# A change to a kernel

A Trainium2 kernel in raw Bass. Each change is traced through the code before it is run; then its result is given, and at the end why.

## The inputs

From the reference program:

~~~python
D_MODEL = 1024
BATCH = 1
SEQ = 2048
DEPTH = 2
DEC_BATCH = 1
DEC_SEQ = 64
PAST_LEN = 2048
F32 = jnp.float32
CHUNK = 64
Q_BLOCK = 128
EPS = 1e-6
N_EVEN = (DEPTH + 1) // 2
N_ODD = DEPTH // 2
H_A = 4
DK_A = 128
DV_A = 128
CONV_W = 4
H_B = 8
Q_LORA = 384
KV_LORA = 256
D_NOPE = 64
D_ROPE = 32
DV_B = 64
ROPE_THETA = 10000.0
H_C = 8
DK_C = 128
DV_C = 128
W_A = H_A * DV_A
W_B = H_B * DV_B
W_C = H_C * DV_C
QKV_A = H_A * (2 * DK_A + DV_A)
IN_E_SPLITS = (QKV_A, H_A, H_A, W_A, Q_LORA, KV_LORA + D_ROPE, W_B)
IN_E = QKV_A + 2 * H_A + W_A + Q_LORA + KV_LORA + D_ROPE + W_B
IN_O = 2 * H_C * DK_C + 2 * W_C
kernel_name = 'hybrid_streaming_gdn_mla_hgrn2_step'
_drawn_inputs = setup_inputs
def setup_inputs(seed: int = 0) -> dict:
    key = jax.random.key(seed)
    ks = jax.random.split(key, 32)
    D = D_MODEL
    def nrm(k, shape, s):
        return jax.random.normal(k, shape, F32) * s
    dt0 = jnp.exp(jax.random.uniform(ks[16], (N_EVEN, H_A), F32, math.log(1e-3), math.log(1e-1)))
    return {
        'x_prompt': nrm(ks[0], (BATCH, SEQ, D), 1.0),
        'x_sample': nrm(ks[1], (DEC_BATCH, DEC_SEQ, D), 1.0),
        'c_prompt': nrm(ks[2], (BATCH, D), 1.0),
        'c_sample': nrm(ks[3], (DEC_BATCH, D), 1.0),
        'cache_ckv': nrm(ks[4], (N_EVEN, DEC_BATCH, PAST_LEN, KV_LORA), 1.0),
        'cache_kr': nrm(ks[5], (N_EVEN, DEC_BATCH, PAST_LEN, D_ROPE), 1.0),
        'state_delta': nrm(ks[6], (N_EVEN, DEC_BATCH, H_A, DK_A, DV_A), 0.1),
        'state_conv': nrm(ks[7], (N_EVEN, DEC_BATCH, CONV_W - 1, QKV_A), 1.0),
        'state_hgrn': nrm(ks[8], (N_ODD, DEC_BATCH, H_C, DK_C, DV_C), 0.1),
        'w_ada': nrm(ks[9], (DEPTH, D, 3 * D), 0.5 * D ** -0.5),
        'b_ada': nrm(ks[10], (DEPTH, 3 * D), 0.01),
        'g_pre': 1.0 + nrm(ks[11], (DEPTH, D), 0.01),
        'g_post': 1.0 + nrm(ks[12], (DEPTH, D), 0.01),
        'w_in_e': nrm(ks[13], (N_EVEN, D, IN_E), D ** -0.5),
        'conv_w': nrm(ks[14], (N_EVEN, CONV_W, QKV_A), CONV_W ** -0.5),
        'a_log': jnp.log(jax.random.uniform(ks[15], (N_EVEN, H_A), F32, 1.0, 16.0)),
        'dt_bias': dt0 + jnp.log(-jnp.expm1(-dt0)),
        'g_norm_a': 1.0 + nrm(ks[17], (N_EVEN, DV_A), 0.01),
        'g_q': 1.0 + nrm(ks[18], (N_EVEN, Q_LORA), 0.01),
        'w_uq': nrm(ks[19], (N_EVEN, Q_LORA, H_B * (D_NOPE + D_ROPE)), Q_LORA ** -0.5),
        'g_kv': 1.0 + nrm(ks[20], (N_EVEN, KV_LORA), 0.01),
        'w_ukv': nrm(ks[21], (N_EVEN, KV_LORA, H_B * (D_NOPE + DV_B)), KV_LORA ** -0.5),
        'w_out_e': nrm(ks[22], (N_EVEN, W_A + W_B, D), (W_A + W_B) ** -0.5),
        'w_in_o': nrm(ks[23], (N_ODD, D, IN_O), D ** -0.5),
        'lb_logits': nrm(ks[24], (DEPTH, H_C * DK_C), 0.1),
        'g_norm_c': 1.0 + nrm(ks[25], (N_ODD, DV_C), 0.01),
        'w_out_o': nrm(ks[26], (N_ODD, W_C, D), W_C ** -0.5),
    }
def setup_inputs(seed=0):
    import zlib
    import numpy as np
    out = dict(_drawn_inputs(seed))
    spreads = {}
    factors = {'cache_ckv': 4.759,
     'cache_kr': 8.0,
     'state_hgrn': 33.696,
     'g_pre': 3.876,
     'g_post': 147.438,
     'g_norm_a': 200.0,
     'g_q': 48.417,
     'g_kv': 32.091,
     'g_norm_c': 200.0,
     'a_log': 2.97}
    for name, (base, spread) in spreads.items():
        noise = np.random.default_rng([zlib.crc32(name.encode()), seed]).standard_normal(out[name].shape)
        drawn = base * np.exp(spread * noise) if base else spread * noise
        out[name] = __import__('jax').numpy.asarray(drawn.astype(out[name].dtype))
    for name, factor in factors.items():
        out[name] = (out[name] * factor).astype(out[name].dtype)
    return out
~~~

## The kernel

This version passes the check below. Parts that the changes do not touch are left out, as marked.

~~~python
from contextlib import ExitStack
import concourse.bass as bass
from concourse import mybir
F32 = mybir.dt.float32
I32 = mybir.dt.int32
ALU = mybir.AluOpType
ACT = mybir.ActivationFunctionType
AX = mybir.AxisListType.X
P = 128
D = 1024
KD = D // P
SEQ = 2048
NT = SEQ // P
TILES = NT + 1
SAMPLE = NT
DEC = 64
CH = 64
PAST = 2048
EPS = 1e-6
HA, DK = 4, 128
QKV = 3 * HA * DK
NCT = QKV // P
HB, NOPE, ROPE, DV = 8, 64, 32, 64
HQ = NOPE + ROPE
QL, KL = 384, 256
# ... lines 26 to 33 left out
class Links:
    def __init__(self, eng, sem, per, tile):
        self.eng, self.sem, self.per, self.k = eng, sem, per, 0
        self.base = tile * per
    def did(self, ins):
        ins.then_inc(self.sem, 1)
        self.k += 1
        return self.k
    def need(self, k):
        self.eng.wait_ge(self.sem, self.base + k)
    def link(self, ins):
        self.need(self.did(ins))
    def end(self):
        assert self.k == self.per, self.k
def stage(nc, ctx):
    def sb(name, shape, dt=F32):
        return ctx.enter_context(nc.sbuf_tensor(name, shape, dt))
# ... lines 51 to 53 left out
    def sem(name):
        sems.append(nc.alloc_semaphore(name))
        return sems[-1]
# ... lines 57 to 77 left out
def last(t):
    return isinstance(t, int) and t == SAMPLE
def cond(t):
    return 1 if last(t) else 0
def modulation(nc, io, keep, w_even, even_in):
    with ExitStack() as ctx:
        sb, ps, sem = stage(nc, ctx)
# ... lines 85 to 87 left out
        rows = sb("rows", [2, 3 * D])
# ... lines 89 to 99 left out
        rows_out, turned = sem("m_rows_out"), sem("m_turned")
        silu = sem("m_silu")
        used = sem("m_used")
        link = sem("m_link")
# ... lines 104 to 165 left out
        def _(dve):
            ln = Links(dve, link, 11, 0)
# ... lines 168 to 231 left out
    S = {n: sem(f"{tag}_{n}") for n in ("x_ms", "x_rs", "xn", "xT", "hT_a", "hT_v")}
    S["x_in"] = [sem(f"{tag}_x_in0"), sem(f"{tag}_x_in1")]
    return S
def in_even(nc, io, keep, scr, w, w_in):
    with ExitStack() as ctx:
        sb, ps, sem = stage(nc, ctx)
# ... lines 238 to 240 left out
        xp = sb("a_xp", [P, NCT, P + 3])
# ... lines 242 to 245 left out
        kv = sb("a_kv", [P, KL + ROPE])
# ... lines 247 to 251 left out
        cw = sb("a_cw", [P, 4, NCT])
# ... lines 253 to 258 left out
        xps = [ps("a_x0"), ps("a_x1")]
        bank = [ps(f"a_p{i}") for i in range(6)]
        S = norm_sems(sem, "a")
        cs_in = [sem("a_cs_in0"), sem("a_cs_in1")]
        stored = [sem("a_stored0"), sem("a_stored1")]
# ... lines 264 to 269 stand in the diff
        block = ctx.enter_context(nc.Block())
        STORES = 6
        OUTS = 6
        @block.sync
        def _(sp):
            def load(t, p):
                if last(t):
                    sp.dma_start(xt[0:DEC, p, :], io["x_sample"][0]).then_inc(S["x_in"][p], 16)
# ... lines 278 to 281 left out
            sp.dma_start(gq[:, :], io["g_q"][0:1, :].to_broadcast([P, QL])).then_inc(const_in, 16)
            sp.dma_start(gkv[:, :], io["g_kv"][0:1, :].to_broadcast([P, KL])).then_inc(const_in, 16)
            for j in range(4):
                sp.dma_start(cw[:, j, :], io["conv_w"][0, j].rearrange("(c p) -> p c", p=P), allow_slow_non_contiguous=True).then_inc(const_in, 16)
            def step(t, p, i):
# ... lines 287 to 292 left out
                sp.wait_ge(act_out, (t + 1) * OUTS)
# ... lines 294 to 305 left out
            for p in range(2):
                sp.wait_ge(stored[p], (TILES + 1 - p) // 2 * STORES * 16)
        @block.gpsimd
        def _(pool):
            def conv_rows(dst, at, cols):
                for j in range(3):
                    pool.dma_start(dst[0, 0, j].rearrange("(c p) -> p c", p=P), xp[:, :, at + j], allow_slow_non_contiguous=True).then_inc(cols, 16)
            def step(t, p, i):
                if isinstance(t, int) and t == NT - 1:
                    pool_norm(pool, t + 1)
                    pool.wait_ge(act_out, t * OUTS + 3)
                    conv_rows(io["p_conv"], P, hist_out)
                    pool.wait_ge(hist, NT)
# ... lines 319 to 333 stand in the diff
                act.wait_ge(hist, t)
                if last(t):
                    act.wait_ge(hist_out, 3 * 16)
                for g in range(3):
                    act.wait_ge(proj, t * 7 + g + 1)
# ... lines 339 to 344 stand in the diff
                act.activation(z[:, p, 0:504], bank[3][:, 8:512], ACT.Silu).then_inc(act_out, 1)
                act.wait_ge(proj, t * 7 + 5)
# ... lines 347 to 352 stand in the diff
                act.activation(z[:, p, 512:1024], bank[0][:, :], ACT.Silu).then_inc(act_out, 1)
            act.wait_ge(S["xT"], 1)
            act_hT(act, 0, 0)
            tiles_of(act, step)
        @block.tensor
        def _(pe):
            def step(t, p, i):
                pe.wait_ge(S["hT_a"], t + 1)
                pe.wait_ge(S["hT_v"], t + 1)
                pe.wait_ge(act_out, t * OUTS)
# ... lines 363 to 366 left out
                                           hT[:, p, k, :], start=k == 0, stop=k == KD - 1)
                    mm.then_inc(proj, 1)
                if not last(t):
# ... lines 370 to 375 stand in the diff
                        pe.wait_ge(act_out, t * OUTS + 1)
                    for k in range(KD):
                        mm = pe.matmul(dst[:, 0:b - a], hT[:, p, k, :], w[:, k, a:b], start=k == 0, stop=k == KD - 1)
# ... lines 379 to 383 left out
        def _(dve):
            def step(t, p, i):
                ln = Links(dve, link, 6, t)
                if not last(t):
                    dve_norm(dve, t + 1, 1 - p, i + p)
                dve.wait_ge(act_out, t * OUTS + 3)
# ... lines 390 to 423 left out
            dve.wait_ge(const_in, 6 * 16)
# ... lines 425 to 434 left out
def delta(nc, io, keep, scr):
    H = HA
    FIRST, LAST = (0, 1, 2), (3, 4)
    with ExitStack() as ctx:
        sb, ps, sem = stage(nc, ctx)
        sc = sb("d_sc", [P, 4, 3 * H, P])
        za = sb("d_za", [P, 2, H, P])
        gcB = sb("d_gcB", [P, 4, H, P])
# ... lines 443 to 449 stand in the diff
        EB, Dm, Em = sb("d_EB", [P, 4, H, P]), sb("d_Dm", [P, H, P]), sb("d_Em", [P, H, P])
        vb, kb, kd, qe, A, MT = (sb(f"d_{n}", [P, 4, H, P]) for n in ("vb", "kb", "kd", "qe", "A", "MT"))
        M, T0, U0, XI = sb("d_M", [P, H, P]), sb("d_T0", [P, H, P]), sb("d_U0", [P, H, P]), sb("d_XI", [P, 5, H, P])
        T, U = sb("d_T", [P, 2, H, P]), sb("d_U", [P, 2, H, P])
        wT, u, vn = sb("d_wT", [P, H, P]), sb("d_u", [P, H, P]), sb("d_vn", [P, H, P])
        St, o, oj = sb("d_S", [P, H, P]), sb("d_o", [P, H, P]), sb("d_oj", [P, H, P])
# ... lines 456 to 468 stand in the diff
        heads = lambda b: b[:, :].rearrange("p (h t) -> p h t", h=H)
        state = lambda ap: ap.rearrange("h d e -> d h e")
        over_tiles = lambda ap: ap.unsqueeze(1).to_broadcast([P, TILES, H])
        every = lambda ap: ap.rearrange("p t h -> p (t h)")
        valid = lambda t: 0 <= t < TILES
        STEPS = range(-3, TILES)
        @block.sync
        def _(sp):
            def load_qkv(t):
                sp.dma_start(sc[:, t % 4, :, :], scr["qkv"][t]).then_inc(q_in[t % 4], 16)
            def load_g(t):
                rows = scr["gc"][t * H:(t + 1) * H, :].rearrange("h t -> (h t)").unsqueeze(0).to_broadcast([P, H * P])
                sp.dma_start(flat(gcB[:, t % 4, :, :]), rows).then_inc(g_in[t % 4], 16)
# ... lines 482 to 498 stand in the diff
                    sp.wait_ge(R["qkvT"], t + 4)
                    load_qkv(t + 7)
                    sp.wait_ge(R["ex"], t + 4)
# ... lines 502 to 504 left out
                if valid(t + 2):
                    sp.wait_ge(R["og"], t + 1)
                    load_z(t + 2)
                if t == NT - 1:
                    sp.wait_ge(R["S"], 2 * NT)
                    sp.dma_start(state(io["p_delta"][0, 0]), St[:, :, :]).then_inc(state_out, 16)
                    sp.wait_ge(state_out, 16)
                    sp.dma_start(St[:, :, :], state(io["state_delta"][0, 0])).then_inc(state_in, 16)
                sp.wait_ge(R["oTc"], t + 1)
                sp.dma_start(scr["oa"][t], flat(oT[:, t % 2, :, :])).then_inc(stored[t % 2], 16)
                if last(t):
                    sp.wait_ge(R["S"], 2 * NT + 1)
                    sp.dma_start(state(io["s_delta"][0, 0]), St[:, :, :]).then_inc(state_out, 16)
            sp.wait_ge(state_out, 32)
            sp.wait_ge(stored[0], (TILES + 1) // 2 * 16)
            sp.wait_ge(stored[1], TILES // 2 * 16)
        @block.gpsimd
        def _(pool):
            for n in range(5):
                pool.tensor_copy(XI[:, n, :, :], over_heads(keep["ident"][:, :], H))
            pool.tensor_copy(T0[:, :, :], over_heads(keep["ident"][:, :], H))
            pool.tensor_copy(U0[:, :, :], over_heads(keep["ident"][:, :], H)).then_inc(R["ident"], 1)
            for t in STEPS:
                a = t + 3
                if valid(a):
                    pool.wait_ge(R["ssm"], a + 1)
                    pool.tensor_tensor(r8[:, a % 2, :], ss8[:, a % 2, :], keep["mhalf"][:, :], ALU.pow).then_inc(R["r8"], 1)
                if valid(t):
                    pool.wait_ge(R["osm"], t + 1)
# ... lines 534 to 557 stand in the diff
                v.then_inc(R["vb"], 1)
            def normed(a):
                act.wait_ge(R["r8"], a + 1)
                since(act, R["kbd"], a)
                for h in range(2 * H):
                    bank = (A0, A1)[h // H]
                    v = act.activation(qk[:, h, :], bank[:, h % H * P:(h % H + 1) * P], ACT.Copy, scale=r8[:, a % 2, h:h + 1])
                v.then_inc(R["qkn"], 1)
# ... lines 566 to 572 stand in the diff
                act.wait_ge(R["qkT"], a + 1)
                since(act, R["kk"], a)
                since(act, R["qe"], a)
                act.copy(flat(qkT[:, 0:H, :]), A0[:, :])
                act.copy(flat(qkT[:, H:2 * H, :]), A1[:, :]).then_inc(R["qkTc"], 1)
            def M_columns(a):
                act.wait_ge(R["MTt"], a + 1)
                act.copy(flat(MT[:, a % 4, :, :]), A1[:, :]).then_inc(R["MTc"], 1)
            def first(b, n):
                act.wait_ge(R["TU1"], 3 * b + n + 1)
                act.copy(flat(T[:, b % 2, :, :]), BT[:, :])
                act.copy(flat(U[:, b % 2, :, :]), BU[:, :]).then_inc(R["K1"], 1)
            def second(c, n):
                act.wait_ge(R["TU2"], 2 * c + n - 2)
                if n == 3:
                    act.copy(flat(T[:, c % 2, :, :]), BT[:, :])
                act.copy(flat(U[:, c % 2, :, :]), BU[:, :]).then_inc(R["K2"], 1)
            def solved(c):
                act.wait_ge(R["wu"], c + 1)
                since(act, R["vn"], 2 * c)
                act.copy(flat(wT[:, :, :]), BX[:, :]).then_inc(R["wTc"], 1)
                act.copy(flat(u[:, :, :]), BO[:, :]).then_inc(R["wuc"], 1)
            def out_squares(t):
                act.wait_ge(R["o_ps"], t + 1)
                for h in range(H):
                    v = act.activation(oj[:, h, :], BO[:, h * P:(h + 1) * P], ACT.Square, scale=float(P) ** -0.5, accum_out=os4[:, h:h + 1])
# ... lines 599 to 611 stand in the diff
                if valid(a):
                    values(a)
                if valid(c):
                    second(c, 3)
# ... lines 616 to 630 left out
                if valid(b):
                    first(b, 2)
                if valid(c):
                    solved(c)
# ... lines 635 to 649 stand in the diff
                since(pe, R["MTc"], a)
                for n, bank in enumerate((A0, A1, A2)):
# ... lines 652 to 657 stand in the diff
                    mm = pe.transpose((A0, A1)[h // H][:, h % H * P:(h % H + 1) * P], qk[:, h, :], ident[:, :])
                mm.then_inc(R["qkT"], 1)
            def products(a):
                pe.wait_ge(R["qkTc"], a + 1)
                pe.wait_ge(R["vb"], a + 1)
                for h in range(H):
                    pe.matmul(A2[:, h * P:(h + 1) * P], qkT[:, H + h, :], qkT[:, H + h, :], start=True, stop=True)
                    mm = pe.matmul(A0[:, h * P:(h + 1) * P], qkT[:, H + h, :], qkT[:, h, :], start=True, stop=True)
                mm.then_inc(R["kk"], 1)
            def M_columns(a):
                pe.wait_ge(R["M"], a + 1)
                for h in range(H):
                    mm = pe.transpose(A1[:, h * P:(h + 1) * P], M[:, h, :], ident[:, :])
                mm.then_inc(R["MTt"], 1)
# ... lines 672 to 717 left out
            def chunk(t, c):
# ... lines 719 to 721 left out
                else:
# ... lines 723 to 725 left out
                    if last(t):
                        pe.wait_ge(state_in, 16)
# ... lines 728 to 731 left out
                mm.then_inc(R["wS"], 1)
                for h in range(H):
                    pe.matmul(BO[lo:hi, h * P:(h + 1) * P], qe[:, t % 4, h, lo:hi], St[:, h, :], start=h == 0, stop=False, skip_group_check=True)
            def into_state(t, c):
                lo, hi = c * CH, (c + 1) * CH
                pe.wait_ge(R["vn"], 2 * t + c + 1)
# ... lines 738 to 741 left out
                mm.then_inc(R["kv"], 1)
            def within(t):
                pe.wait_ge(R["A"], t + 1)
                for h in range(H):
                    mm = pe.matmul(BO[:, h * P:(h + 1) * P], A[:, t % 4, h, :], vn[:, h, :], start=False, stop=h == H - 1, skip_group_check=True)
                mm.then_inc(R["o_ps"], 1)
            def out_columns(t):
                pe.wait_ge(R["og"], t + 1)
                pe.wait_ge(R["S"], 2 * t + (1 if last(t) else 2))
                for h in range(H):
                    mm = pe.transpose(BS[:, h * P:(h + 1) * P], o[:, h, :], ident[:, :])
# ... lines 753 to 759 stand in the diff
                if valid(t):
                    chunk(t, 0)
                if valid(b):
# ... lines 763 to 792 left out
                if valid(b):
                    TU_first(b, 2)
                if valid(c):
# ... lines 796 to 805 stand in the diff
                dve.wait_ge(R["e8"], 1)
                dve.tensor_scalar(u8[:, :, :], e8[:, :, :], 1.0, None, ALU.add).then_inc(R["u8"], 1)
                dve.wait_ge(R["u8"], 1)
                ln.link(dve.reciprocal(beta[:, :, :], u8[:, :, 0:H]))
                ln.link(dve.tensor_scalar(nbeta[:, :, :], beta[:, :, :], -1.0, None, ALU.mult))
                ln.link(dve.tensor_scalar(w4[:, :, :], u8[:, :, H:8], -1.0, None, ALU.add))
                ln.link(dve.tensor_tensor(w4[:, :, :], e8[:, :, H:8], w4[:, :, :], ALU.subtract))
                dve.wait_ge(R["ln"], 1)
# ... lines 814 to 844 stand in the diff
                dve.tensor_tensor(kb[:, a % 4, :, :], qk[:, H:2 * H, :], bc(bg[:, a, :], P), ALU.mult)
                dve.tensor_tensor(kd[:, a % 4, :, :], qk[:, H:2 * H, :], bc(ek[:, a, :], P), ALU.mult).then_inc(R["kbd"], 1)
            def grown(a):
                dve.wait_ge(R["qkTc"], a + 1)
                dve.wait_ge(R["ex"], a + 1)
                since(dve, R["o_ps"], a - 3)
                dve.tensor_tensor(qe[:, a % 4, :, :], qkT[:, 0:H, :], EB[:, a % 4, :, :], ALU.mult).then_inc(R["qe"], 1)
            def into(dst, mask, src, at, done):
                dve.memset(hold[:, at:at + 1], 0.0)
                dve.copy_predicated(dst, mask.bitcast(I32).unsqueeze(1).to_broadcast([P, H, P]), src).then_inc(done, 1)
            def inner(a):
                dve.wait_ge(R["kk"], a + 1)
# ... lines 857 to 859 left out
                v.then_inc(R["M"], 1)
            def within(a):
                dve.tensor_tensor(A[:, a % 4, :, :], heads(A0), Em[:, :, :], ALU.mult).then_inc(R["A"], 1)
            def pairs(a):
                dve.wait_ge(R["M"], a + 1)
# ... lines 865 to 877 left out
            def new_values(t, c):
                lo, hi = c * CH, (c + 1) * CH
                dve.wait_ge(R["wS"], 2 * t + c + 1)
                since(dve, R["o_ps"], t)
                dve.tensor_tensor(flat(vn[lo:hi, :, :]), flat(u[lo:hi, :, :]), BS[lo:hi, :], ALU.subtract).then_inc(R["vn"], 1)
            def update(t, c):
                if last(t) and c:
                    return
                dve.wait_ge(R["kv"], 2 * t + c + 1)
# ... lines 887 to 890 left out
            def mean(t):
                dve.wait_ge(R["osq"], t + 1)
                dve.tensor_scalar(os4[:, :], os4[:, :], EPS, None, ALU.add).then_inc(R["osm"], 1)
            def gated(t):
                dve.wait_ge(R["or"], t + 1)
                dve.wait_ge(z_in[t % 2], (t // 2 + 1) * 16)
                since(dve, R["oTt"], t)
                for h in range(H):
                    v = dve.scalar_tensor_tensor(out=o[:, h, :], in0=BO[:, h * P:(h + 1) * P], scalar=or4[:, h:h + 1], in1=za[:, t % 2, h, :],
                                                 op0=ALU.mult, op1=ALU.mult)
                v.then_inc(R["og"], 1)
            gates()
            for t in STEPS:
                a, b, c = t + 3, t + 2, t + 1
# ... lines 905 to 915 stand in the diff
                if valid(t):
                    update(t, 0)
                    new_values(t, 1)
# ... lines 919 to 939 left out
def keys(nc, io, keep, scr, kT, V, sample):
    G = 4
    tag = "ks" if sample else "kp"
    with ExitStack() as ctx:
        sb, ps, sem = stage(nc, ctx)
# ... lines 945 to 980 left out
        def _(pe):
            pe.wait_ge(w_in, 2 * 16)
            n = 0
            for g in range(N):
                p = g % 2
                tiles, rows = parts(g)
# ... lines 987 to 1013 left out
        def drain(eng, copy, odd, done):
            def f(g, n):
                tiles, rows = parts(g)
# ... lines 1017 to 1030 left out
        def _(act):
            f, n = drain(act, act.copy, 0, k_a), 0
            for g in range(N):
                tiles, rows = parts(g)
# ... lines 1035 to 1042 left out
        def _(dve):
            dve.memset(kr[:, :, :, 0:NOPE], 0.0).then_inc(zeroed, 1)
            f, n = drain(dve, dve.tensor_copy, 1, k_v), 0
            for g in range(N):
                tiles, rows = parts(g)
# ... lines 1048 to 1052 left out
def attention(nc, io, keep, scr, kT, V, sample):
# ... lines 1054 to 1056 left out
    with ExitStack() as ctx:
        sb, ps, sem0 = stage(nc, ctx)
        sem = lambda n: sem0(f"{tag}_{n}")
        wu = sb(f"{tag}_wu", [P, 3, HB * HQ])
# ... lines 1061 to 1083 left out
        parts, rot, sums, inv, g_r, gT, obT_r, init = (
            sem(n) for n in ("parts", "rot", "sums", "inv", "gate", "gateT", "obT", "init"))
        block = ctx.enter_context(nc.Block())
        scale = float(HQ) ** -0.5
        flat = sps[:, :, :].rearrange("p a b -> p (a b)")
# ... lines 1089 to 1113 left out
        after = lambda z: sizes[z.m + 1] if z.m + 1 < len(sizes) else None
# ... lines 1115 to 1159 left out
        def _(pe):
            pe.wait_ge(w_in, 3 * 16)
            ident = keep["ident"]
# ... lines 1163 to 1218 left out
            def products(z, j, b):
# ... lines 1220 to 1224 left out
                for i in range(4 * b, min(4 * b + 4, z.kt)):
                    rows = min(P, z.n - i * P)
# ... lines 1227 to 1325 left out
        def _(dve):
# ... lines 1327 to 1354 left out
            def gates(z):
                m = z.m
                dve.wait_ge(exp_r, z.exps(HB - 1))
                dve.tensor_reduce(l8[:, :], ls[:, m % 2, :, :], AX, ALU.add).then_inc(sums, 1)
                dve.wait_ge(sums, m + 1)
                dve.reciprocal(rc[:, :], l8[:, :]).then_inc(inv, 1)
                dve.wait_ge(inv, m + 1)
                dve.wait_ge(z_in[m % 2], (m // 2 + 1) * 16)
                dve.tensor_tensor(G[:, :].rearrange("p (h e) -> p h e", h=HB), zb[:, m % 2, :].rearrange("p (h e) -> p h e", h=HB),
                                  bc(rc[:, :], DV), ALU.mult).then_inc(g_r, 1)
# ... lines 1365 to 1393 left out
def gate_rows(nc, keep, layer, sb, sem, banks, gB, tag, dg=None):
    if dg is None:
        dg = sb(f"{tag}_dg", [P, 2 * KD, P])
    diag, rows, got = sem(f"{tag}_diag"), sem(f"{tag}_rows"), sem(f"{tag}_got")
# ... lines 1398 to 1400 left out
            u = dve.tensor_scalar(dg[:, n, :], keep["ident"][:, :], keep["gg"][:, layer, c, k:k + 1], None, ALU.mult)
# ... lines 1402 to 1419 left out
        sb, ps, sem = stage(nc, ctx)
# ... lines 1421 to 1498 left out
def in_odd(nc, io, keep, scr, w_ahead, ahead_in):
    with ExitStack() as ctx:
        sb, ps, sem = stage(nc, ctx)
# ... lines 1502 to 1513 left out
        xps = [ps("e_x0"), ps("e_x1")]
        bank = [ps(f"e_p{i}") for i in range(4)]
        S = norm_sems(sem, "e")
        w_in, proj, a_out, v_out, fg_r, k_r, lf_r, G_r, lk_r, Gk_r, hTr_r, init = (
# ... lines 1518 to 1521 left out
        flat = lambda b: b.rearrange("p h t -> p (h t)")
# ... lines 1523 to 1658 left out
def hgrn(nc, io, keep, scr):
    H = HC
    NL = len(LEVELS)
    with ExitStack() as ctx:
        sb, ps, sem = stage(nc, ctx)
# ... lines 1664 to 1667 left out
        gnT = sb("h_gnT", [P, 1])
        EG, ED = sb("h_EG", [P, H, P]), sb("h_ED", [P, 2, H])
        DL, EL, QLv = sb("h_DL", [P, 2, 2, 512]), sb("h_EL", [P, 2, 2, 512]), sb("h_QL", [P, 2, 512])
        A = sb("h_A", [P, 2, H, P])
        kdT, kd, qe = sb("h_kdT", [P, 2, H, P]), sb("h_kd", [P, H, P]), sb("h_qe", [P, 2, H, P])
        St = sb("h_S", [P, H, P])
# ... lines 1674 to 1681 left out
        R = {n: sem("h_" + n) for n in names}
# ... lines 1683 to 1685 left out
        x_in, const_in, state_out, state_in, init = (sem("h_" + n) for n in ("x_in", "const", "so", "si", "init"))
# ... lines 1687 to 1689 left out
        flat = lambda b: b.rearrange("p h t -> p (h t)")
# ... lines 1691 to 1773 left out
        def _(act):
# ... lines 1775 to 1779 left out
            def level(u, p, n):
# ... lines 1781 to 1784 left out
                else:
                    rows = EL[:, 0, 0, :].rearrange("p (j n a) -> p j n a", j=H // 2, a=2)
# ... lines 1787 to 1789 left out
            def between_halves(u, p):
# ... lines 1791 to 1793 left out
                for e in range(2):
                    rows = slice(e * CH, (e + 1) * CH)
# ... lines 1796 to 1802 left out
            def squares(t):
                act.wait_ge(R["o_ps"], t + 1)
                since(act, R["or"], t)
                for h in range(H):
                    a = act.activation(sqj[:, h, :], out_of(h), ACT.Square, scale=float(P) ** -0.5, accum_out=os8[:, h:h + 1])
                a.then_inc(R["sq"], 1)
# ... lines 1809 to 1854 left out
        def _(pe):
            pe_rows(pe)
            ident = keep["ident"]
# ... lines 1858 to 1968 left out
        def _(dve):
            dve.tensor_copy(IJ[:, 0, :], keep["ident"][:, :])
            dve.tensor_copy(IJ[:, 1, :], keep["ident"][:, ::-1]).then_inc(R["turn"], 1)
# ... lines 1972 to 1976 left out
                dve.tensor_copy(dst[:, 0], blocks(keep["levels"][:, n, :]))
# ... lines 1978 to 1982 left out
            def differences(u, p, n, i=None):
# ... lines 1984 to 1988 left out
                if n:
                    rows = DL[:, n % 2, 0, :].rearrange("p (j n a b) -> p j n a b", j=H // 2, a=2, b=b)
# ... lines 1991 to 2017 left out
                dve.tensor_tensor(qe[:, p, :, :], rq[:, p, 0, :, :], EG[:, :, :], ALU.mult).then_inc(R["qe"], 1)
# ... lines 2019 to 2130 left out
def program(nc, io):
    scr = {n: nc.dram_tensor("scr_" + n, list(s), F32, kind="Internal").ap() for n, s in (
# ... lines 2133 to 2135 left out
        keep = {n: ctx.enter_context(nc.sbuf_tensor("k_" + n, list(s), F32)) for n, s in (
            ("ident", (P, P)), ("cums", (P, P)), ("strict", (P, P)), ("blk", (P, P)), ("low1", (P, P)),
            ("levels", (P, 6, P)), ("ones", (P, P)), ("mhalf", (P, 8)), ("lb", (P, 2, KD)),
            ("mA", (P, 2, 2, KD)), ("mB", (P, 2, 2, KD)), ("gg", (P, 2, 2, KD)))}
        even = ExitStack()
        sb, _, sem = stage(nc, even)
# ... lines 2142 to 2160 left out
OUTS = (("y_prompt", (1, SEQ, D)), ("y_sample", (1, DEC, D)), ("p_delta", (1, 1, HA, DK, DK)), ("p_conv", (1, 1, 3, QKV)),
# ... lines 2162 to 2164 left out
def constants():
    import numpy as np
    a = np.arange(P)
    same = (a[:, None] // CH) == (a[None, :] // CH)
    levels = np.zeros((P, 6, P), np.float32)
# ... lines 2170 to 2193 left out
    io = {n: nc.dram_tensor(n, a.shape, F32, kind="ExternalInput").ap() for n, a in arrays.items()}
    for n, s in OUTS:
        io[n] = nc.dram_tensor(n, s, F32, kind="ExternalOutput").ap()
# ... lines 2197 to 2199 left out
~~~

## The check

Each version is built for the chip and then run in the instruction-level simulator with its race detector on. The run must end, and the outputs must be finite and agree with the reference within bounds. A version can fail by a data race, a semaphore race, a deadlock, NaN or inf, wrong values, a read of memory that it has not written, or a refusal by the build. The simulator fills memory that was never written with NaN and refuses most reads of bytes that still belong to an earlier tile.

## Change 1, to the kernel above

~~~diff
--- before.py
+++ after.py
@@ -264,6 +264,8 @@
         const_in = sem("a_const_in")
         proj, act_out, kv_out = sem("a_proj"), sem("a_act_out"), sem("a_kv_out")
         conv, silu_q, hist = sem("a_conv"), sem("a_silu_q"), sem("a_hist")
+        edge, rows3 = sb("a_edge", [P, 3, NCT]), sb("a_rows3", [3 * NCT, P])
+        edge_r, rows_t, rows_out, rows_st = sem("a_edge"), sem("a_rows_t"), sem("a_rows_out"), sem("a_rows_st")
         lat_ms, lat_rs, lat = sem("a_lat_ms"), sem("a_lat_rs"), sem("a_lat")
         link, hist_in, hist_out = sem("a_link"), sem("a_hist_in"), sem("a_hist_out")
         dve_norm, pool_norm, pe_tr, act_hT, dve_hT = norm_transpose(0, keep, xt, xn, ms, rs, hT, xps, S)
@@ -319,15 +321,16 @@
                     for j in range(3):
                         pool.dma_start(xp[:, :, j], io["state_conv"][0, 0, j].rearrange("(c p) -> p c", p=P), allow_slow_non_contiguous=True).then_inc(hist_in, 16)
                 elif last(t):
-                    pool.wait_ge(act_out, t * OUTS + 3)
-                    conv_rows(io["s_conv"], DEC, hist_out)
+                    pool.wait_ge(rows_out, 1)
+                    pool.dma_start(io["s_conv"][0, 0].rearrange("j (c p) -> (j c) p", p=P), rows3[:, :]).then_inc(rows_st, 16)
                 else:
                     pool_norm(pool, t + 1)
                 pool.wait_ge(lat_ms, t + 1)
                 pool.tensor_tensor(rs2[:, :], ms2[:, :], keep["mhalf"][:, 0:2], ALU.pow).then_inc(lat_rs, 1)
             pool_norm(pool, 0)
             tiles_of(pool, step)
-            pool.wait_ge(hist_out, 6 * 16)
+            pool.wait_ge(hist_out, 3 * 16)
+            pool.wait_ge(rows_st, 16)
         @block.scalar
         def _(act):
             def step(t, p, i):
@@ -339,6 +342,9 @@
                     act.copy(xp[:, 4 * g:4 * g + 4, 3:], bank[g][:, :].rearrange("p (c t) -> p c t", c=4)).then_inc(act_out, 1)
                 if not last(t):
                     act_hT(act, t + 1, 1 - p)
+                else:
+                    act.wait_ge(act_out, t * OUTS + 3)
+                    act.copy(edge[:, :, :], xp[:, :, DEC:DEC + 3].rearrange("p c j -> p j c")).then_inc(edge_r, 1)
                 act.wait_ge(proj, t * 7 + 4)
                 act.wait_ge(stored[p], i * (STORES * 16))
                 act.copy(ba[:, p, :], bank[3][:, 0:8])
@@ -347,6 +353,9 @@
                 act.wait_ge(lat, t)
                 act.activation(z[:, p, 504:512], bank[4][:, 0:8], ACT.Silu)
                 act.copy(cq[:, :], bank[4][:, 8:392]).then_inc(act_out, 1)
+                if last(t):
+                    act.wait_ge(rows_t, 1)
+                    act.copy(rows3[:, :], xps[0][0:3 * NCT, 0:P]).then_inc(rows_out, 1)
                 act.wait_ge(conv, t + 1)
                 act.activation(cv[:, p, :, :], cv[:, p, :, :], ACT.Silu).then_inc(silu_q, 1)
                 act.wait_ge(proj, t * 7 + 7)
@@ -370,6 +379,9 @@
                     pe_tr(pe, t + 1)
                 for g, (a, b) in enumerate(EVEN_GROUPS):
                     dst = bank[0] if g == 3 else bank[3 + g]
+                    if g == 2 and last(t):
+                        pe.wait_ge(edge_r, 1)
+                        pe.transpose(xps[0][0:3 * NCT, 0:P], edge.rearrange("p j c -> p (j c)"), keep["ident"][:, :]).then_inc(rows_t, 1)
                     if g == 2:
                         pe.wait_ge(kv_out, t)
                     if g == 3:
@@ -443,7 +455,7 @@
         dtb, nea, gnT = sb("d_dtb", [P, H]), sb("d_nea", [P, H]), sb("d_gnT", [P, 1])
         ba, e8, u8 = (sb(f"d_{n}", [P, TILES, 8]) for n in ("ba", "e8", "u8"))
         xa, w4, l4, g, beta, nbeta, gc, tl, bg, ek = (sb(f"d_{n}", [P, TILES, H]) for n in ("xa", "w4", "l4", "g", "beta", "nbeta", "gc", "tl", "bg", "ek"))
-        gcT = sb("d_gcT", [TILES * H, P])
+        gcT, gx = sb("d_gcT", [TILES * H, P]), sb("d_gx", [P, H, P])
         lowT, maskD, maskE = sb("d_lowT", [P, 5, P]), sb("d_maskD", [P, P]), sb("d_maskE", [P, P])
         dk8, ss8, r8 = sb("d_dk8", [P, 8]), sb("d_ss8", [P, 2, 8]), sb("d_r8", [P, 2, 8])
         sqj, qk, qkT = sb("d_sqj", [P, 2 * H, P]), sb("d_qk", [P, 2 * H, P]), sb("d_qkT", [P, 2 * H, P])
@@ -456,13 +468,13 @@
         os4, or4 = sb("d_os4", [P, H]), sb("d_or4", [P, H])
         oT, hold = sb("d_oT", [P, 2, H, P]), sb("d_hold", [P, 8])
         A0, A1, A2, BX, BT, BU, BS, BO = (ps(f"d_b{i}") for i in range(8))
-        pe_names = "qkvT qkT kk MTt X1 X2 TU1 TU2 wu wS kv o_ps oTt gates lows"
+        pe_names = "qkvT qkT kk MTt X1 X2 TU1 TU2 wu wS kv o_ps oTt gates gcB0 lows"
         act_names = "ss qkn vb ex qkTc MTc K1 K2 wTc wuc osq oTc e8 ln expd gcTc"
-        dve_names = "ssm kbd DE qe M A T0 U0 C1 C2 vn S osm og x8 u8 g tl batch init"
+        dve_names = "ssm kbd DE qe M A T0 U0 C1 C2 vn S osm og x8 u8 g tl batch init lowT gx"
         R = {n: sem("d_" + n) for n in (pe_names + " " + act_names + " " + dve_names + " r8 or ident").split()}
         q_in, g_in = ([sem(f"d_{n}{i}") for i in range(4)] for n in ("q_in", "g_in"))
         z_in, stored = [sem("d_z0"), sem("d_z1")], [sem("d_st0"), sem("d_st1")]
-        const_in, ba_in, gc_out, state_out, state_in = (sem("d_" + n) for n in ("const", "ba_in", "gc_out", "s_out", "s_in"))
+        const_in, ba_in, gn_in, gc_out, state_out, state_in = (sem("d_" + n) for n in ("const", "ba_in", "gn_in", "gc_out", "s_out", "s_in"))
         link = sem("d_link")
         block = ctx.enter_context(nc.Block())
         flat = lambda b: b.rearrange("p h t -> p (h t)")
@@ -482,17 +494,17 @@
             def load_z(t):
                 sp.dma_start(flat(za[:, t % 2, :, :]), scr["z"][t, :, 0:H * P]).then_inc(z_in[t % 2], 16)
             sp.dma_start(ba[:, :, :], scr["ba"].rearrange("t p c -> p t c")).then_inc(ba_in, 16)
+            sp.dma_start(nea[:, :], io["a_log"][0:1, :].to_broadcast([P, H])).then_inc(const_in, 16)
             sp.dma_start(dtb[:, :], io["dt_bias"][0:1, :].to_broadcast([P, H])).then_inc(const_in, 16)
-            sp.dma_start(nea[:, :], io["a_log"][0:1, :].to_broadcast([P, H])).then_inc(const_in, 16)
-            sp.dma_start(gnT[:, :], io["g_norm_a"][0:1, :].rearrange("a p -> p a"), allow_slow_non_contiguous=True).then_inc(const_in, 16)
             for t in range(4):
                 load_qkv(t)
+            sp.dma_start(gnT[:, :], io["g_norm_a"][0:1, :].rearrange("a p -> p a"), allow_slow_non_contiguous=True).then_inc(gn_in, 16)
             load_z(0)
             load_z(1)
             sp.wait_ge(R["gcTc"], 1)
             sp.dma_start(scr["gc"], gcT[:, :]).then_inc(gc_out, 16)
             sp.wait_ge(gc_out, 16)
-            for t in range(4):
+            for t in range(1, 4):
                 load_g(t)
             for t in STEPS:
                 if valid(t + 7):
@@ -534,24 +546,25 @@
                     pool.tensor_tensor(or4[:, :], os4[:, :], keep["mhalf"][:, 0:H], ALU.pow).then_inc(R["or"], 1)
         @block.scalar
         def _(act):
-            def gates():
-                act.wait_ge(const_in, 48)
-                act.activation(nea[:, :], nea[:, :], ACT.Exp)
-                act.wait_ge(R["x8"], 1)
-                act.activation(e8[:, :, :], e8[:, :, :], ACT.Exp, scale=-1.0).then_inc(R["e8"], 1)
-                act.wait_ge(R["u8"], 1)
-                act.activation(l4[:, :, :], u8[:, :, H:8], ACT.Ln).then_inc(R["ln"], 1)
-                act.wait_ge(R["gates"], 1)
-                act.copy(gcT[:, :], BS[0:TILES * H, 0:P]).then_inc(R["gcTc"], 1)
-                act.wait_ge(R["tl"], 1)
-                act.activation(bg[:, :, :], gc[:, :, :], ACT.Exp)
-                act.activation(ek[:, :, :], tl[:, :, :], ACT.Exp).then_inc(R["expd"], 1)
             def squares(a):
                 act.wait_ge(R["qkvT"], a + 1)
                 for h in range(2 * H):
                     bank = (A0, A1)[h // H]
                     u_ = act.activation(sqj[:, h, :], bank[:, h % H * P:(h % H + 1) * P], ACT.Square, accum_out=ss8[:, a % 2, h:h + 1])
                 u_.then_inc(R["ss"], 1)
+            def gates():
+                act.wait_ge(const_in, 32)
+                act.activation(nea[:, :], nea[:, :], ACT.Exp)
+                act.wait_ge(R["x8"], 1)
+                act.activation(e8[:, :, :], e8[:, :, :], ACT.Exp, scale=-1.0).then_inc(R["e8"], 1)
+                act.wait_ge(R["u8"], 1)
+                act.activation(l4[:, :, :], u8[:, :, H:8], ACT.Ln).then_inc(R["ln"], 1)
+                squares(0)
+                act.wait_ge(R["gates"], 1)
+                act.copy(gcT[:, :], BS[0:TILES * H, 0:P]).then_inc(R["gcTc"], 1)
+                act.wait_ge(R["tl"], 1)
+                act.activation(bg[:, :, :], gc[:, :, :], ACT.Exp)
+                act.activation(ek[:, :, :], tl[:, :, :], ACT.Exp).then_inc(R["expd"], 1)
             def values(a):
                 for h in range(H):
                     v = act.activation(vb[:, a % 4, h, :], A2[:, h * P:(h + 1) * P], ACT.Copy, scale=beta[:, a, h:h + 1])
@@ -566,7 +579,7 @@
             def decays(a):
                 act.wait_ge(R["DE"], a + 1)
                 since(act, R["S"], 2 * (a - 3))
-                act.activation(flat(EB[:, a % 4, :, :]), flat(gcB[:, a % 4, :, :]), ACT.Exp)
+                act.activation(flat(EB[:, a % 4, :, :]), flat(gcB[:, a % 4, :, :]) if a else BO[:, :], ACT.Exp)
                 act.activation(flat(Dm[:, :, :]), flat(Dm[:, :, :]), ACT.Exp, scale=-1.0)
                 act.activation(flat(Em[:, :, :]), flat(Em[:, :, :]), ACT.Exp).then_inc(R["ex"], 1)
             def qk_columns(a):
@@ -599,13 +612,14 @@
                 v.then_inc(R["osq"], 1)
             def out_columns(t):
                 act.wait_ge(R["oTt"], t + 1)
+                act.wait_ge(gn_in, 16)
                 since(act, stored[t % 2], t // 2 * 16)
                 act.activation(flat(oT[:, t % 2, :, :]), BS[:, :], ACT.Copy, scale=gnT[:, 0:1]).then_inc(R["oTc"], 1)
             gates()
             act.wait_ge(R["batch"], 1)
             for t in STEPS:
                 a, b, c = t + 3, t + 2, t + 1
-                if valid(a):
+                if valid(a) and a:
                     squares(a)
                 if valid(b):
                     first(b, 0)
@@ -635,15 +649,6 @@
         @block.tensor
         def _(pe):
             ident, cums, blk = keep["ident"], keep["cums"], keep["blk"]
-            for n in range(5):
-                mm = pe.transpose((A0, A1)[n // 4][:, n % 4 * P:(n % 4 + 1) * P], keep["levels"][:, n + 1, :], ident[:, :])
-            mm.then_inc(R["lows"], 1)
-            pe.wait_ge(R["g"], 1)
-            pe.matmul(BT[:, 0:TILES * H], cums[:, :], every(g[:, :, :]), start=True, stop=True)
-            pe.matmul(BU[:, 0:TILES * H], blk[:, :], every(g[:, :, :]), start=True, stop=True)
-            pe.matmul(BS[0:TILES * H, 0:P], every(g[:, :, :]), cums[:, :], start=True, stop=True).then_inc(R["gates"], 1)
-            pe.wait_ge(R["init"], 1)
-            pe.wait_ge(R["gcTc"], 1)
             def columns(a):
                 pe.wait_ge(q_in[a % 4], (a // 4 + 1) * 16)
                 since(pe, R["A"], a)
@@ -652,6 +657,22 @@
                     for h in range(H):
                         mm = pe.transpose(bank[:, h * P:(h + 1) * P], sc[:, a % 4, n * H + h, :], ident[:, :])
                 mm.then_inc(R["qkvT"], 1)
+            for n in range(5):
+                mm = pe.transpose((BX, BO)[n // 4][:, n % 4 * P:(n % 4 + 1) * P], keep["levels"][:, n + 1, :], ident[:, :])
+            mm.then_inc(R["lows"], 1)
+            columns(0)
+            pe.wait_ge(R["g"], 1)
+            pe.matmul(BT[:, 0:TILES * H], cums[:, :], every(g[:, :, :]), start=True, stop=True)
+            pe.matmul(BU[:, 0:TILES * H], blk[:, :], every(g[:, :, :]), start=True, stop=True)
+            pe.matmul(BS[0:TILES * H, 0:P], every(g[:, :, :]), cums[:, :], start=True, stop=True).then_inc(R["gates"], 1)
+            pe.wait_ge(R["lowT"], 1)
+            pe.wait_ge(R["gx"], 1)
+            for h in range(H):
+                mm = pe.matmul(BO[:, h * P:(h + 1) * P], gx[:, h, :], cums[:, :], start=True, stop=True)
+            mm.then_inc(R["gcB0"], 1)
+            pe.wait_ge(R["init"], 1)
+            pe.wait_ge(R["gcTc"], 1)
+            pe.wait_ge(R["tl"], 1)
             def qk_columns(a):
                 pe.wait_ge(R["qkn"], a + 1)
                 for h in range(2 * H):
@@ -753,7 +774,7 @@
                 mm.then_inc(R["oTt"], 1)
             for t in STEPS:
                 a, b, c = t + 3, t + 2, t + 1
-                if valid(a):
+                if valid(a) and a:
                     columns(a)
                 if valid(b):
                     X_first(b, 0)
@@ -796,10 +817,34 @@
                     solve(c)
         @block.vector
         def _(dve):
+            def roots(a):
+                dve.wait_ge(R["ss"], a + 1)
+                dve.scalar_tensor_tensor(out=ss8[:, a % 2, :], in0=ss8[:, a % 2, :], scalar=EPS, in1=dk8[:, :], op0=ALU.add, op1=ALU.mult).then_inc(R["ssm"], 1)
+            def exponents(a):
+                rows = gcB[:, a % 4, :, :] if a else heads(BO)
+                if a:
+                    dve.wait_ge(g_in[a % 4], (a // 4 + (1 if a % 4 else 0)) * 16)
+                else:
+                    dve.wait_ge(R["gcB0"], 1)
+                    dve.wait_ge(R["tl"], 1)
+                for h in range(H):
+                    dve.scalar_tensor_tensor(out=Dm[:, h, :], in0=rows[:, h, :], scalar=gc[:, a, h:h + 1], in1=maskD[:, :], op0=ALU.subtract, op1=ALU.max)
+                    v = dve.scalar_tensor_tensor(out=Em[:, h, :], in0=rows[:, h, :], scalar=gc[:, a, h:h + 1], in1=maskE[:, :], op0=ALU.subtract, op1=ALU.min)
+                v.then_inc(R["DE"], 1)
             def gates():
-                ln = Links(dve, link, 10, 0)
+                ln = Links(dve, link, 8, 0)
+                dve.tensor_scalar(maskD[:, :], keep["strict"][:, :], -1.0, -1.0e4, ALU.add, ALU.mult)
+                dve.tensor_scalar(maskE[:, :], keep["cums"][:, :], -1.0, 1.0e4, ALU.add, ALU.mult)
+                dve.memset(dk8[:, 0:H], float(DK))
+                dve.memset(dk8[:, H:8], 1.0)
+                dve.memset(St[:, :, :], 0.0).then_inc(R["init"], 1)
+                dve.wait_ge(R["lows"], 1)
+                dve.tensor_copy(lowT[:, 0:4, :], BX[:, :].rearrange("p (n t) -> p n t", t=P))
+                dve.tensor_copy(lowT[:, 4, :], BO[:, 0:P]).then_inc(R["lowT"], 1)
+                dve.wait_ge(R["init"], 1)
+                dve.wait_ge(R["lowT"], 1)
                 dve.wait_ge(ba_in, 16)
-                dve.wait_ge(const_in, 48)
+                dve.wait_ge(const_in, 32)
                 dve.tensor_copy(e8[:, :, 0:H], ba[:, :, 0:H])
                 ln.link(dve.tensor_tensor(xa[:, :, :], ba[:, :, H:8], over_tiles(dtb[:, :]), ALU.add))
                 dve.scalar_tensor_tensor(out=e8[:, :, H:8], in0=xa[:, :, :], scalar=-1.0, in1=xa[:, :, :], op0=ALU.mult, op1=ALU.max).then_inc(R["x8"], 1)
@@ -814,31 +859,17 @@
                 ln.link(dve.tensor_tensor(w4[:, :, :], w4[:, :, :], l4[:, :, :], ALU.add))
                 ln.link(dve.scalar_tensor_tensor(out=w4[:, :, :], in0=xa[:, :, :], scalar=0.0, in1=w4[:, :, :], op0=ALU.max, op1=ALU.add))
                 dve.scalar_tensor_tensor(out=g[:, :, :], in0=w4[:, :, :], scalar=-1.0, in1=over_tiles(nea[:, :]), op0=ALU.mult, op1=ALU.mult).then_inc(R["g"], 1)
+                dve.wait_ge(R["g"], 1)
+                dve.tensor_copy(gx[:, :, :], g[:, 0, :].unsqueeze(2).to_broadcast([P, H, P])).then_inc(R["gx"], 1)
                 dve.wait_ge(R["gates"], 1)
                 ln.link(dve.tensor_copy(every(gc[:, :, :]), BT[:, 0:TILES * H]))
                 dve.tensor_tensor(every(tl[:, :, :]), BU[:, 0:TILES * H], every(gc[:, :, :]), ALU.subtract).then_inc(R["tl"], 1)
-                dve.wait_ge(R["lows"], 1)
-                ln.link(dve.tensor_copy(lowT[:, 0:4, :], A0[:, :].rearrange("p (n t) -> p n t", t=P)))
-                ln.link(dve.tensor_copy(lowT[:, 4, :], A1[:, 0:P]))
-                dve.tensor_scalar(maskD[:, :], keep["strict"][:, :], -1.0, -1.0e4, ALU.add, ALU.mult)
-                dve.tensor_scalar(maskE[:, :], keep["cums"][:, :], -1.0, 1.0e4, ALU.add, ALU.mult)
-                dve.memset(dk8[:, 0:H], float(DK))
-                dve.memset(dk8[:, H:8], 1.0)
-                dve.memset(St[:, :, :], 0.0).then_inc(R["init"], 1)
-                dve.wait_ge(R["init"], 1)
+                roots(0)
+                exponents(0)
                 dve.wait_ge(R["ident"], 1)
                 dve.wait_ge(R["expd"], 1)
                 ln.end()
                 dve.tensor_tensor(bg[:, :, :], beta[:, :, :], bg[:, :, :], ALU.mult).then_inc(R["batch"], 1)
-            def roots(a):
-                dve.wait_ge(R["ss"], a + 1)
-                dve.scalar_tensor_tensor(out=ss8[:, a % 2, :], in0=ss8[:, a % 2, :], scalar=EPS, in1=dk8[:, :], op0=ALU.add, op1=ALU.mult).then_inc(R["ssm"], 1)
-            def exponents(a):
-                dve.wait_ge(g_in[a % 4], (a // 4 + 1) * 16)
-                for h in range(H):
-                    dve.scalar_tensor_tensor(out=Dm[:, h, :], in0=gcB[:, a % 4, h, :], scalar=gc[:, a, h:h + 1], in1=maskD[:, :], op0=ALU.subtract, op1=ALU.max)
-                    v = dve.scalar_tensor_tensor(out=Em[:, h, :], in0=gcB[:, a % 4, h, :], scalar=gc[:, a, h:h + 1], in1=maskE[:, :], op0=ALU.subtract, op1=ALU.min)
-                v.then_inc(R["DE"], 1)
             def keys_scaled(a):
                 dve.wait_ge(R["qkn"], a + 1)
                 since(dve, R["kv"], 2 * (a - 3))
@@ -905,11 +936,11 @@
                 if valid(b):
                     pairs_T(b)
                     first(b, 0)
-                if valid(a):
+                if valid(a) and a:
                     roots(a)
                 if valid(t):
                     new_values(t, 0)
-                if valid(a):
+                if valid(a) and a:
                     exponents(a)
                 if valid(c):
                     second(c, 3)
~~~

### Trace

1. Hunks in order.
   - in_even names: SBUF `edge` [128,3,12] and `rows3` [36,128], and four semaphores.
   - in_even pool: on the last tile one DMA of `rows3` replaces three of `xp`; the final waits become `hist_out` 48 and `rows_st` 16.
   - in_even ACT: on the last tile, copy `xp` columns to `edge`, and later `xps[0]` to `rows3`.
   - in_even PE: transpose `edge` into `xps[0]` before group 2.
   - delta names: `gx` (2 KiB); semaphores `gcB0`, `lowT`, `gx`, `gn_in`.
   - delta SP: `const_in` carries two loads, `gnT` goes to `gn_in`, `load_g(0)` is dropped.
   - delta ACT: `squares(0)` inside `gates`, `decays(0)` reads `BO`, `out_columns` waits `gn_in`, the loop skips a=0.
   - delta PE: lows go to `BX`/`BO`, `columns(0)` is early, new `gcB0` matmuls into `BO`, new `tl` wait.
   - delta DVE: masks, lowT and init first, 8 links, `gx`, then `roots(0)` and `exponents(0)` in `gates`.

2. Edge columns. The ACT copy writes token n at `xp` column n+3, so the last three sample tokens 61..63 sit at 64..66. `xp[:, :, DEC:DEC + 3]` is 64..66, the same as the old `at + j` with at=64. The three producing copies are ACT's own; `act.wait_ge(act_out, t * OUTS + 3)` is 99 at t=16. Prior tiles give 96 and the copies 3, and every printed increment of `act_out` is ACT's. The read is ordered.

3. Transpose. `edge` viewed as [128,36] with the identity [128,128] gives [36,128], row j*12+c, column p. The Trainium skill's TensorE page gives `out = in.T @ identity`, which matches. `edge.rearrange(...)` is called on the tensor rather than on a slice; the passing code printed here slices its on-chip tensors first, while the language's indexing examples apply `rearrange` to a tensor. This stays a small build risk. The destination DRAM view `j (c p) -> (j c) p` merges strides 1536 = 12*128 and 128, so it is 36 rows of 128, equal to `rows3`.

4. Does `xps[0]` still hold tile 16's normalised transposes? Before any t=16 matmul PE waits `hT_a` and `hT_v` at 17, the signals of both evacuations. `pe_tr` is skipped for the last tile. The only later reader is ACT after `rows_t`. The bank is free.

5. Cycle test at t=16. ACT issues `edge_r` after proj 115, before waiting for proj 116. PE does groups 0 and 1 (proj 116, 117), then needs `edge_r`, already on its way. ACT reaches `rows_t` after the cq copy; PE has issued the transpose without needing anything later from ACT. Pool waits `rows_out`, then `lat_ms` 17, and its pow releases DVE. ACT's `conv` wait comes after `rows_out`. No loop forms. `hist_out` now totals 48: ACT's last-tile wait of 48 is met by p_conv, and so is the final pool wait.

6. `g_in[0]` without `load_g(0)`. The left-out lines hold the in-loop load; the wait on `ex` t+4 before them fits tile t+7. For slot 0 the arrivals are then tile 4 → 16, tile 8 → 32, tile 12 → 48, tile 16 → 64. `exponents` waits (a//4 + 0)*16 = 16, 32, 48, 64. Slots 1..3 wait (a//4+1)*16 with their first loads kept: a=1 → 16, a=5 → 32. The counts agree. Tile 4's load into slot 0 waits `ex` 1.

7. Value of `BO`. `gx[:, h, :]` repeats g[:,0,h] over 128 columns, so gx.T @ cums gives every partition the sum over k of g[k] cums[k,n]. That is the row `gcT` holds for tile 0, head h, formerly broadcast from DRAM. `heads(BO)` slices h the same way. `gx` is written after a wait on `g`, and PE waits `gx`. Each exponent instruction has one PSUM tensor input and an SBUF mask, which is legal.

8. `BO` and `BX` order. The lows transposes write both; DVE copies after `lows`; PE waits `lowT`, incremented by the second, later DVE copy, before writing `BO`. DVE reads `BO` after `gcB0`; ACT's `decays(0)` reads it after `DE`, so the DVE and ACT reads do not overlap. Could PE overwrite `BO` during the Exp? Its next `BO` use is in solving tile 0 at t=-1, beyond the step that consumes M(0). The wait lines of `inner` and `solve` are left out, but M is built from the decays ACT exponentiates, with `ex` placed after the `BO` read. The dependence covers it.

9. BT, BU, BS. `init` no longer comes after the DVE reads of BT and BU, so that old guard is gone. The added `pe.wait_ge(R["tl"], 1)` replaces it: `tl` follows the gc copy from BT and reads BU. `gcTc` still guards BS. `gcB0` touches only BO while ACT reads BS and DVE reads BT and BU, so the banks are distinct.

10. Early tile 0. PE `columns(0)` needs only `q_in[0]` 16 and fills A0..A2, no longer used by the lows. ACT `squares(0)` waits `qkvT` 1; `ss8` slot 0 is fresh. `roots(0)` waits `ss` and reads `dk8`, behind the DVE wait on `init`. `exponents(0)` reads masks behind the same wait and `gc` behind its link and `tl`. The loops of PE, ACT and DVE each skip a=0 for exactly these calls, while pool keeps r8 for 0 and finds `ssm` 1. No increment is doubled or missing.

11. Start-up cycle. DVE lowT needs only lows; x8 → e8 → u8 → ln → g; PE gates needs g. ACT `squares(0)` sits before the gates wait and depends on `columns(0)`, which precedes PE's `g` wait. PE `gcB0` precedes its waits on `gcTc` and `tl`. DVE then finds `gates`, `ss`, `gcB0` and `expd` in turn. ACT's `expd` needs only `tl`. It runs through.

12. Counts. Links: xa, beta, nbeta, two w4, two more w4, gc = 8, against the declared 8. `const_in` has two loads, 32 in total, and both waits ask 32, so a partial sum cannot pass. `gnT`'s printed reader is ACT `out_columns`, after `gn_in` 16.

13. Forecast. No ordering or counting fault appears. The riskiest new access is ACT's Exp of `BO` in `decays(0)`, closed before it by `DE` and after it by `ex` feeding M. What remains is builder acceptance of the unsliced rearrange and the left-out waits. A pass is expected.

Verdict before the run: it passes the check (chance of passing: 84 in 100).

### Result

The version passed the check. It also gave the right result on a Trainium2 chip.

## Why change 1 passed

A near version failed with a data race:

~~~text
RaceCondition: Single-core race (core 0)
WRITE(d_gcB) without proper synchronization with prior op WRITE(d_gcB) that updates d_g_in0 to 16, but this WRITE only waited on d_g_in0 >= 0. Both are SDMA packets (numbered per (queue, engine) ring, over the whole run, in the order their producers registered them): prior is packets on HWDGE queue of SP (qSPDynamicHW) engines 0,1,2,3,4,5,6,7,8,9,10,11,12,13,14,15 (#177 on engine 0); current is packets on HWDGE queue of SP (qSPDynamicHW) engines 0,1,2,3,4,5,6,7,8,9,10,11,12,13,14,15 (#182 on engine 0): same ring (engine 0), but no packet from #177 up to (not including) #182 carries DMB or WB,  [cut]
[cut]
~~~

From that version to this one (the hunks that bear on the fault; 6 others are left out):

~~~diff
--- before.py
+++ after.py
@@ -493,5 +505,5 @@
             sp.dma_start(scr["gc"], gcT[:, :]).then_inc(gc_out, 16)
             sp.wait_ge(gc_out, 16)
-            for t in range(4):
+            for t in range(1, 4):
                 load_g(t)
             for t in STEPS:
@@ -812,5 +824,5 @@
                 rows = gcB[:, a % 4, :, :] if a else heads(BO)
                 if a:
-                    dve.wait_ge(g_in[a % 4], (a // 4 + 1) * 16)
+                    dve.wait_ge(g_in[a % 4], (a // 4 + (1 if a % 4 else 0)) * 16)
                 else:
                     dve.wait_ge(R["gcB0"], 1)
~~~

`exponents(0)` now takes its rows from `heads(BO)` and waits on `gcB0`. Nothing therefore waits for a first load into slot 0 of `gcB`. The place most likely to break is tile 4's load into the same slot, issued after an `ex` wait that no longer implies that such a load has landed.

`for t in range(1, 4):` closes this: slot 0 gets no start-up load, so tile 4's load is its first write. The DVE wait, `(a // 4 + (1 if a % 4 else 0)) * 16`, then asks 16, 32, 48, 64 for tiles 4, 8, 12, 16, one arrival each. Each of these waits precedes the DVE work behind `ex`, which orders the next load.

The near version kept `for t in range(4):` and asked `(a // 4 + 1) * 16`. Its message names two writes of `d_gcB` on SP's HWDGE queue, the prior one raising `d_g_in0` to 16 and the current one having waited only for 0. Likely they are the loads of tiles 0 and 4. The rule is in the message and in the Trainium skill's DMA page: two DMAs on one queue that write the same bytes are not ordered by the queue; the completion semaphore, waited at its full count, orders them.

The trace in hindsight. The forecast was right. Step 6 decided it: it took the first load of slot 0 as gone and recounted the waits as 16, 32, 48, 64, which recount correctly. It checked the counts and named the `ex` 1 wait of tile 4's load, but did not say that a kept `load_g(0)` would have no waiter and would race with tile 4's load. The 8 links, 99 for `act_out` and 48 for `hist_out` also recount. Step 6 rested on the left-out in-loop load, step 8 on left-out waits in `inner` and `solve`, and step 10 on the left-out definition of `since`. The result settles step 3's doubt on the unsliced `edge.rearrange` and step 13's on those waits for this run.

To carry over. When a consumer is moved from a DMA-filled slot to another source, check whether the slot's old load still has a waiter before the next load into it. If that load is dropped, recount every later wait on the slot's semaphore.
